# A change to a kernel

A Trainium2 kernel in Tile. Each change is traced through the code before it is run; then its result is given, and at the end why.

## The inputs

From the reference program:

~~~python
D_MODEL = 1024
BATCH = 1
SEQ = 256
DEPTH = 2
GRID_W = 64
CTX_LEN = 256
CHUNK = 128
Q_BLOCK = 128
ROPE_BASE = 10000.0
EPS = 1e-6
BRANCH_DIM = D_MODEL // 2
N_BRANCH = 4
CONV_DIM = BRANCH_DIM
CONV_WIDTH = 31
SSM_INNER = BRANCH_DIM
SSM_HEAD_DIM = 64
SSM_HEADS = SSM_INNER // SSM_HEAD_DIM
SSM_GROUPS = 2
SSM_STATE = 128
SSM_CONV = 5
SSM_XBC = SSM_INNER + 2 * SSM_GROUPS * SSM_STATE
RET_HEADS = 4
RET_QK_DIM = 64
RET_INNER = BRANCH_DIM
RET_V_DIM = RET_INNER // RET_HEADS
MLA_HEADS = 8
MLA_NOPE = 64
MLA_ROPE = 32
MLA_V = BRANCH_DIM // MLA_HEADS
MLA_Q_RANK = 384
MLA_KV_RANK = 256
MLA_INNER = MLA_HEADS * MLA_V
FFN_DIM = ((8 * D_MODEL // 3 + 255) // 256) * 256
IN_SPLITS = (
    2 * CONV_DIM,
    SSM_INNER, SSM_XBC, 2 * SSM_HEADS,
    RET_HEADS * RET_QK_DIM, RET_HEADS * RET_QK_DIM, RET_INNER, RET_INNER,
    MLA_Q_RANK, MLA_KV_RANK, MLA_ROPE,
    N_BRANCH * D_MODEL,
)
N_IN = sum(IN_SPLITS)
kernel_name = 'hybrid_gated_parallel_dit_block'
~~~

The reference program's inputs, by name, type and shape:

~~~text
x: float32 [1, 256, 1024]
c: float32 [1, 1024]
ctx: float32 [1, 256, 1024]
c_ctx: float32 [1024]
w_ada: float32 [2, 1024, 6144]
b_ada: float32 [2, 6144]
norm1_g: float32 [2, 1024]
norm2_g: float32 [2, 1024]
w_in: float32 [2, 1024, 8880]
conv_w: float32 [2, 31, 512]
conv_b: float32 [2, 512]
conv_ln_g: float32 [2, 512]
conv_ln_b: float32 [2, 512]
ssm_conv_w: float32 [2, 5, 1024]
ssm_conv_b: float32 [2, 1024]
ssm_dt_bias: float32 [2, 2, 8]
ssm_a_log: float32 [2, 2, 8]
ssm_d: float32 [2, 8]
ssm_norm_g: float32 [2, 512]
ret_decay: float32 [2, 2, 4]
ret_gn_g: float32 [2, 512]
ret_gn_b: float32 [2, 512]
mla_q_norm_g: float32 [2, 384]
mla_kv_norm_g: float32 [2, 256]
mla_w_uq: float32 [2, 384, 768]
mla_w_ukv: float32 [2, 256, 1024]
w_branch: float32 [2, 4, 512, 1024]
w_out: float32 [2, 1024, 1024]
w_ffn_in: float32 [2, 1024, 5632]
w_ffn_out: float32 [2, 2816, 1024]
final_norm_g: float32 [1024]
~~~

## The kernel

This version passes the check below. Parts that the changes do not touch are left out, as marked.

~~~python
import itertools
from collections import deque
from contextlib import ExitStack
import numpy as np
import concourse.bass as bass
import concourse.tile as tile
from concourse import mybir
from concourse._compat import with_exitstack
F32 = mybir.dt.float32
F32R = mybir.dt.float32r
I32 = mybir.dt.int32
AF = mybir.ActivationFunctionType
ALU = mybir.AluOpType
AX = mybir.AxisListType
D = 1024
KD = D // 128
SEQ = 256
T = 512
L = 2
GRID_W = 64
EPS = 1e-6
CW = 31
FFN = 2816
KF = FFN // 128
NSLOT = 76
LOOK = 10e3
NMM = 4
FP = ("m", "srm")
ALL = slice(None)
NRAW = 2
GATES = (8, 16)
SIZES = (1024, 512, 1024, 16, 256, 256, 512, 512, 384, 256, 32, 4096)
OFF = {}
_o = 0
for _n, _s in zip(("conv", "z", "xbc", "dt", "rq", "rk", "rv", "rg", "cq", "ckv", "kr", "gate"), SIZES):
    OFF[_n] = _o
    _o += _s
PCOL = {}
_o = 0
for _n, _s in (("n1g", 8), ("n2g", 8), ("bada", 48), ("convw", 4 * CW), ("convb", 4), ("lng", 4), ("lnb", 4),
               ("scw", 40), ("scb", 8), ("ssmd", 4), ("ssmg", 4), ("gng", 4), ("gnb", 4), ("qng", 3), ("kvng", 2),
               ("dtb", 16), ("alog", 16), ("rdec", 8), ("fing", 8)):
    PCOL[_n] = (_o, _s)
    _o += _s
NPAR = _o
CCOL = {}
_o = 0
for _n, _s in (("ident", 128), ("triu", 128), ("tril", 128), ("ones", 128), ("perma", 128), ("permb", 128),
               ("cosr", 256), ("sinr", 256), ("cosm", 256), ("sinm", 256), ("delta", 384), ("adelta", 384)):
    CCOL[_n] = (_o, _s)
    _o += _s
NCON = _o
def ffn_groups(l):
    return [(0, 11), (11, 22)] if l == 0 else [(0, 22)]
def n_blocks():
    return L * (70 * KD + 18 + 16 + 128 + 64 + 3 * KD * KF + 32) + (L - 1) * (64 + 11 * KD)
NGROUP = (n_blocks() + 15) // 16
def ar(o, n=128):
    return np.arange(o, o + n)
def heads(first, n, stride, off, size):
    return np.concatenate([stride * h + off + np.arange(size) for h in range(first, first + n)])
class Slots:
    def __init__(self, pool, n):
        self.pool, self.free, self.of, self.k = pool, deque(range(n)), {}, 0
        self.low = n
        self.half, self.users = {}, {}
    def _slot(self, shape, dtype):
        i = self.free.popleft()
        self.low = min(self.low, len(self.free))
        self.k += 1
        return i, self.pool.tile(shape, dtype, tag=f"s{i}", name=f"u{self.k}", bufs=1)
    def __call__(self, shape, dtype=F32):
        n = int(np.prod(shape[1:]))
        if n > 256:
            i, t = self._slot(shape, dtype)
        else:
            if dtype in self.half:
                i, two = self.half.pop(dtype)
                t = two[0:shape[0], 1, 0:n]
            else:
                i, two = self._slot([128, 2, 256], dtype)
                self.half[dtype] = (i, two)
                t = two[0:shape[0], 0, 0:n]
            if len(shape) == 3:
                t = t.rearrange("p (a b) -> p a b", a=shape[1])
        self.users[i] = self.users.get(i, 0) + 1
        self.of[id(t)] = (i, t)
        return t
    def pair(self, n):
        return self([128, n], F32R), self([128, n], F32R)
    def put(self, *ts):
        for t in ts:
            if isinstance(t, (tuple, list)):
                self.put(*t)
                continue
            i = self.of.pop(id(t))[0]
            self.users[i] -= 1
            if self.users[i] == 0:
                for d, (j, _) in list(self.half.items()):
                    if j == i:
                        del self.half[d]
                self.free.append(i)
@with_exitstack
def trunk(ctx: ExitStack, tc: tile.TileContext, xin: bass.AP, cin: bass.AP, par: bass.AP, con: bass.AP,
          w_ada: bass.AP, wst: bass.AP, out: bass.AP, wlist: list):
    nc = tc.nc
    V, A, G, PE = nc.vector, nc.scalar, nc.gpsimd, nc.tensor
    PS = bass.MemoryType.PSUM
    cpool = ctx.enter_context(tc.tile_pool(name="const", bufs=1))
    ppool = ctx.enter_context(tc.tile_pool(name="par", bufs=2))
    wpool = ctx.enter_context(tc.tile_pool(name="w", bufs=3))
    upool = ctx.enter_context(tc.tile_pool(name="u", bufs=1))
    small = ctx.enter_context(tc.tile_pool(name="small", bufs=4))
    psm = ctx.enter_context(tc.tile_pool(name="psm", bufs=NMM, space=PS))
    psx = ctx.enter_context(tc.tile_pool(name="psx", bufs=8 - NMM, space=PS))
    U = Slots(upool, NSLOT)
    dpool = ctx.enter_context(tc.tile_pool(name="dram", bufs=1, space=bass.MemoryType.DRAM))
    spill = dpool.tile([128, KD, SEQ], F32, name="spill")
    cnt = [0]
    def nm(s):
        cnt[0] += 1
        return f"{s}_{cnt[0]}"
    def mm():
        return psm.tile([128, 512], F32, tag="mm", name=nm("mm"))
    def mx():
        return psx.tile([128, 512], F32, tag="mx", name=nm("mx"))
    def sm(shape, tag, dtype=F32, bufs=2):
        return small.tile(shape, dtype, tag=tag, name=nm(tag), bufs=bufs)
    def width(o):
        n_ = 1
        for d_ in o.shape[1:]:
            n_ *= d_
        return n_
    def stt(o, i0, s, i1, op0, op1):
        clk["dve"] += 65 + 1.17 * width(o)
        V.scalar_tensor_tensor(out=o, in0=i0, scalar=s, in1=i1, op0=op0, op1=op1)
    def tt(o, i0, i1, op):
        clk["dve"] += 65 + 1.1 * width(o)
        V.tensor_tensor(out=o, in0=i0, in1=i1, op=op)
    def red(o, i, op):
        clk["dve"] += 65 + 1.15 * width(i)
        V.tensor_reduce(out=o, in_=i, axis=AX.X, op=op)
    def ts(o, i0, s1, op0, s2=None, op1=None):
        clk["dve"] += 65 + 0.8 * width(o)
        if op1 is None:
            V.tensor_scalar(out=o, in0=i0, scalar1=s1, scalar2=None, op0=op0)
        else:
            V.tensor_scalar(out=o, in0=i0, scalar1=s1, scalar2=s2, op0=op0, op1=op1)
    MUL, ADD, SUB, MAX = ALU.mult, ALU.add, ALU.subtract, ALU.max
    def split(hi, lo, src, scale=None):
        if scale is None:
            A.copy(hi, src)
            tt(lo, src, hi.bitcast(F32), SUB)
        else:
            A.activation(hi, src, AF.Copy, scale=scale)
            stt(lo, src, scale, hi.bitcast(F32), MUL, SUB)
    def mm3(o, ah, al, bh, bl, start, stop):
        clk["pe"] += 1.26 * width(o)
        PE.matmul(o, ah, bh, start=start, stop=False, skip_group_check=True)
        PE.matmul(o, ah, bl, start=False, stop=False, skip_group_check=True)
        PE.matmul(o, al, bh, start=False, stop=stop, skip_group_check=True)
    clk = {"pe": 0.0, "dve": 0.0}
    def mmx(o, a, b, start, stop):
        if len(a) == 2:
            mm3(o, a[0], a[1], b[0], b[1], start, stop)
        else:
            clk["pe"] += 1.68 * width(o)
            PE.matmul(o, a[0], b[0], start=start, stop=stop, skip_group_check=True)
    def mmp(o, c, a, b, start, stop):
        clk["pe"] += 2 * 0.94 * width(b[0])
        for e in range(2):
            r = slice(64 * e, 64 * e + 64)
            PE.matmul(o[r, c], a[:, r], b[e], start=start, stop=stop, tile_position=(0, 64 * e), skip_group_check=True)
    def cut(op, *idx):
        return tuple(t[idx] for t in op)
    def operand(f32, src, shape, scale=None):
        own = id(src) in U.of
        if f32:
            if own and scale is None:
                return (src,)
            t = U(shape)
            if scale is None:
                A.copy(t, src)
            else:
                A.activation(t, src, AF.Copy, scale=scale)
            res = (t,)
        else:
            res = U(shape, F32R), U(shape, F32R)
            split(*res, src, scale)
        if own:
            U.put(src)
        return res
    xs = []
# ... lines 194 to 197 left out
    c_raw = cpool.tile([128, KD, 2], F32, name="c_raw")
    A.dma_start(c_raw, cin)
    nres = CCOL["delta"][0]
    cons = cpool.tile([128, nres], F32, name="cons")
    A.dma_start(cons[:, 0:128], con[:, 0:128])
    def C(n):
        o, s = CCOL[n]
        return cons[:, o:o + s]
    params = []
    for l in range(L):
        t = cpool.tile([128, NPAR], F32, name=f"par{l}")
        A.dma_start(t, par[l])
        params.append(t)
    ident = C("ident")
    cs = cpool.tile([128, KD, 32], F32, name="cs")
    G.memset(cs, 0.0)
    ct = cpool.tile([128, KD, 2], F32, name="ct")
    A.activation(ct, c_raw, AF.Tanh, scale=0.5)
    stt(ct, ct, 1.0, c_raw, ADD, MUL)
    ts(cs[:, :, 0:2], ct, 0.5, MUL)
    AHEAD = 2
    W = {"ahead": AHEAD, "pos": 0, "dma": 0, "split": 0, "raw": {}, "hl": {}}
    def w_ensure(chunk):
        top = min(chunk + W["ahead"], 2 * NGROUP - 1)
        while W["split"] <= top:
            c = W["split"]
            while W["dma"] <= min(c // 2 + NRAW - 1, NGROUP - 1):
                g = W["dma"]
                t = wpool.tile([128, 2048], F32, tag="raw", name=nm("raw"), bufs=NRAW)
                nc.sync.dma_start(t, wst[g])
                W["raw"][g] = t
                W["dma"] += 1
            r = W["raw"][c // 2][:, (c % 2) * 1024:(c % 2 + 1) * 1024]
            hi = wpool.tile([128, 1024], F32R, tag="whi", name=nm("whi"))
            lo = wpool.tile([128, 1024], F32R, tag="wlo", name=nm("wlo"))
            with tc.high_priority():
                split(hi, lo, r)
            W["hl"][c] = (hi, lo)
            if c % 2:
                del W["raw"][c // 2]
            W["hl"].pop(c - 8, None)
            W["split"] += 1
    def w_take(blocks, align=1):
        W["pos"] = (W["pos"] + align - 1) // align * align
        pos = W["pos"]
        wlist.append((pos, blocks))
        W["pos"] += len(blocks)
        return pos
    def w_block(b, n=1):
        w_ensure(b // 8)
        hi, lo = W["hl"][b // 8]
        o = (b % 8) * 128
        return hi[:, o:o + 128 * n], lo[:, o:o + 128 * n]
    def linear(arr, nk, cols, X, N, k0=0, c0=0):
        pos = w_take([(arr, k0 + k, cols) for k in range(nk)])
        ps = mm()
        c = slice(c0, c0 + N)
        for k in range(nk):
            wh, wl = w_block(pos + k)
            mm3(ps[:, c], wh, wl, X[k][0][:, c], X[k][1][:, c], k == 0, k == nk - 1)
        return ps
    def linears_by_stream(specs, X, n):
# ... lines 260 to 263 left out
        for s in range(n):
            c = slice(s * SEQ, (s + 1) * SEQ)
            for i, ps in enumerate(pss):
                for k in range(KD):
                    wh, wl = w_block(pos[i] + k)
# ... lines 269 to 273 left out
    mods = [ppool.tile([128, 48, 2], F32, tag="mod", name=f"mod{l}") for l in range(L)]
    def ada_finish(l, gq, ps):
        sb = U([128, 512])
        A.copy(sb, ps)
        p2 = mx()
        for b in range(4):
            PE.transpose(p2[:, b * 128:(b + 1) * 128], sb[:, b * 128:(b + 1) * 128], ident)
        U.put(sb)
        o, _ = PCOL["bada"]
        bd = params[l][:, o + gq * 16:o + gq * 16 + 16]
        tt(mods[l][:, gq * 16:(gq + 1) * 16, :].rearrange("p (j b) s -> p j b s", j=4),
           p2.rearrange("p (b j m) -> p j b m", b=4, j=4)[:, :, :, 0:2],
           bd.rearrange("p (j b) -> p j b", j=4).unsqueeze(3).to_broadcast([128, 4, 4, 2]), ADD)
    def ada0():
        ps = mx()
        tl = {}
        for k in range(KD):
# ... lines 291 to 294 left out
        for k in range(KD):
            for j in range(4):
                t = tl[k, j]
                PE.matmul(ps[32 * j:32 * j + 32, :], cs[:, k, :], t, start=k == 0, stop=k == KD - 1,
                          tile_position=(0, 32 * j), skip_group_check=True)
                U.put(t)
        ada_finish(0, 0, ps)
    def ada_steps(l, gq):
        ps = mx()
        for k in range(KD):
            t = wpool.tile([128, 2048], F32, tag="raw", name=nm("raw"), bufs=NRAW)
            nc.sync.dma_start(t, w_ada[l, k * 128:(k + 1) * 128, gq * 2048:(gq + 1) * 2048])
            for j in range(4):
                PE.matmul(ps[32 * j:32 * j + 32, :], cs[:, k, :], t[:, j * 512:(j + 1) * 512], start=k == 0,
                          stop=k == KD - 1, tile_position=(0, 32 * j), skip_group_check=True)
            yield
        ada_finish(l, gq, ps)
        yield
    def rsqrt(v, shape):
        y, s, ti = sm(shape, "rs_y"), sm(shape, "rs_s"), sm(shape, "rs_i", I32)
        ts(ti, v.bitcast(I32), 1, ALU.logical_shift_right)
        ts(y.bitcast(I32), ti, -1, MUL, 0x5F3759DF, ADD)
        for _ in range(3):
            stt(s, y, -0.5, y, MUL, MUL)
            tt(s, s, v, MUL)
            stt(y, s, 1.5, y, ADD, MUL)
        return y
    def tok_sums(sums, N):
        nb = N // 128
        r = sm([128, len(sums), nb], "toks")
        for i, s in enumerate(sums):
            p = mx()
            for b in range(nb):
                PE.transpose(p[:, b * 128:(b + 1) * 128], s[:, b * 128:(b + 1) * 128], ident)
            red(r[:, i, :], p[:, :N].rearrange("p (b t) -> p b t", t=128), ADD)
        return r
    def rstd_of(sums, N, n):
        r = tok_sums(sums, N)
        ts(r, r, 1.0 / n, MUL, EPS, ADD)
        return rsqrt(r, [128, len(sums), N // 128])
    def bcast(r, N):
        p = mx()
        for b in range(N // 128):
            PE.matmul(p[:, b * 128:(b + 1) * 128], r[:, b:b + 1].to_broadcast([128, 128]), ident, start=True, stop=True,
                      skip_group_check=True)
        return p
    def sq_add(acc, src, N):
        t = U([128, N])
        A.activation(t[:, :N], src, AF.Square)
        if acc is None:
            return t
        tt(acc[:, :N], acc[:, :N], t[:, :N], ADD)
        U.put(t)
        return acc
    def stats(acc):
        rs = rstd_of([acc], SEQ, D)
        U.put(acc)
        return bcast(rs[:, 0, :], SEQ)
    def modulation(l, gname, ct0):
        o, _ = PCOL[gname]
        a = sm([128, KD, 2], "moda")
        stt(a, mods[l][:, ct0 + 8:ct0 + 16, :], 1.0, params[l][:, o:o + 8].unsqueeze(2).to_broadcast([128, 8, 2]), ADD, MUL)
        return a, mods[l][:, ct0:ct0 + 8, :]
    def norm_apply(hx, src, s, rb, ab):
        c = slice(s * SEQ, (s + 1) * SEQ)
        for k in range(KD):
            y = U([128, SEQ])
            hi, lo = hx[k]
            b = ab[1][:, k, s:s + 1]
            stt(y, src[k][:, c], ab[0][:, k, s:s + 1], rb[:, 0:SEQ], MUL, MUL)
            A.activation(hi[:, c], y, AF.Identity, bias=b)
            stt(lo[:, c], y, b, hi[:, c].bitcast(F32), ADD, SUB)
            U.put(y)
    fill = deque()
    def filler(n=1):
        for _ in range(n):
            while fill:
                try:
                    next(fill[0])
                    break
                except StopIteration:
                    fill.popleft()
    def interleave(lin, mix, lookahead):
        gens, done, alive = {"lin": lin, "mix": mix}, set(), {"lin": True, "mix": True}
        waits = {"lin": None, "mix": None}
        def step(w):
            try:
                r = next(gens[w])
                if r is not None and r.startswith("+"):
                    done.add(r[1:])
                else:
                    waits[w] = r
            except StopIteration:
                alive[w] = False
        while alive["lin"] or alive["mix"]:
            can = {}
            for w in gens:
                if waits[w] in done:
                    waits[w] = None
                can[w] = alive[w] and waits[w] is None
            if can["lin"] and can["mix"]:
                step("mix" if clk["dve"] + lookahead < clk["pe"] else "lin")
            elif can["lin"]:
                step("lin")
            else:
                assert can["mix"], waits
                step("mix")
    accs = [None, None]
    for k in range(KD):
        for s in range(2):
            accs[s] = sq_add(accs[s], xs[k][:, s * SEQ:(s + 1) * SEQ], SEQ)
    rbs = [stats(a_) for a_ in accs]
    ada0()
    fill.append(ada_steps(0, 1))
    fill.append(ada_steps(0, 2))
    ab = modulation(0, "n1g", 0)
    hx = [U.pair(T) for _ in range(KD)]
    for s in range(2):
        norm_apply(hx, xs, s, rbs[s], ab)
    U.put(xs)
    for l in range(L):
        last = l == L - 1
        ns = 1 if last else 2
        N = SEQ * ns
        nb = N // 128
        prm = params[l]
        mod = mods[l]
        fs, fr, fm = (m_ in FP[l] for m_ in "srm")
        def P(n, i=0, w=1):
            o, _ = PCOL[n]
            return prm[:, o + i:o + i + w]
        if not last:
            fill.append(ada_steps(l + 1, 0))
            fill.append(ada_steps(l + 1, 1))
            fill.append(ada_steps(l + 1, 2))
        convw = ppool.tile([128, 4 * CW], F32, tag="convw", name=nm("convw"))
        ts(convw, P("convw", 0, 4 * CW), 0.5, MUL)
        dpar = ppool.tile([128, 24], F32, tag="dpar", name=nm("dpar"))
        ts(dpar[:, 0:4], P("ssmd", 0, 4), 0.5, MUL)
        ts(dpar[:, 4:8], P("ssmg", 0, 4), 0.5, MUL)
        ts(dpar[:, 8:12], P("lnb", 0, 4), 0.5, MUL)
        na = ppool.tile([128, 16], F32, tag="na", name=nm("na"))
        A.activation(na, P("alog", 0, 16), AF.Exp)
        ts(na, na, -1.0, MUL)
        lg = ppool.tile([128, 4, 8], F32, tag="lg", name=nm("lg"))
        A.activation(lg[:, 0, :], P("rdec", 0, 8), AF.Exp)
        ts(lg[:, 1, :], lg[:, 0, :], -256.0, MUL)
        ts(lg[:, 2, :], lg[:, 0, :], -1.0, MUL)
        br, R, E = {}, {}, {}
        def win(name, i, n, cols=None):
            return linear(("w_in", l), KD, ar(OFF[name] + 128 * i) if cols is None else cols, hx, n)
        def silu2(ps_, n):
            t_ = U([128, n])
            A.activation(t_[:, :n], ps_[:, :n], AF.Tanh, scale=0.5)
            stt(t_[:, :n], t_[:, :n], 1.0, ps_[:, :n], ADD, MUL)
            return t_
        def taps(dst, src, n, w0, nt, b):
            s_ = n // SEQ
            dv, sv = (t_[:, :n].rearrange("p (s t) -> p s t", s=s_) for t_ in (dst, src))
            h_ = nt // 2
            ts(dst[:, :n], src[:, :n], w0(h_), MUL, b, ADD)
            yield
            for d in [x for m in range(1, h_ + 1) for x in (m, -m)]:
                a_, b_ = max(0, -d), SEQ - max(0, d)
                stt(dv[:, :, a_:b_], sv[:, :, a_ + d:b_ + d], w0(h_ + d), dv[:, :, a_:b_], MUL, ADD)
                yield
        def lin():
            misc_cols = np.full(128, -1)
            misc_cols[0:16] = ar(OFF["dt"], 16)
            misc_cols[64:96] = ar(OFF["kr"], 32)
            def zs():
                for i in range(4):
                    R["z", i] = silu2(win("z", i, N), N)
                    yield f"+z{i}"
                    filler()
            warm = [("misc", misc_cols)] + [(c, ar(OFF["xbc"] + 128 * c)) for c in (0, 1)]
            if last:
                yield from zs()
            pss = linears_by_stream([(("w_in", l), cols) for _, cols in warm], hx, 2)
            R["misc"], R["xbc", 0], R["xbc", 1] = (U([128, 512]) for _ in range(3))
            for t, ps in zip((R["misc"], R["xbc", 0], R["xbc", 1]), pss):
                A.copy(t, ps)
            yield "+misc"
            yield "+xbc0"
            yield "+xbc1"
            for g in range(2):
                for c in (2 * g, 2 * g + 1, 4 + g, 6 + g):
# ... lines 482 to 485 left out
                    R["xbc", c] = U([128, n])
                    A.copy(R["xbc", c][:, :n], ps[:, :n])
                    yield f"+xbc{c}"
                    filler()
            for name, nt, n, gn in (("ckv", 2, T, "kvng"), ("cq", 3, N, "qng")):
                a_ = None
                for i in range(nt):
                    ps = win(name, i, n)
                    t = U([128, n])
                    A.copy(t[:, :n], ps[:, :n])
                    a_ = sq_add(a_, t[:, :n], n)
                    R[name, i] = t
                    filler()
                    yield None
                R[name] = rank_norm(name, nt, n, gn, a_)
                yield f"+{name}"
            if not last:
                yield from zs()
            for i in range(4):
                pa = win("conv", i, N)
                pg = win("conv", 4 + i, N)
                t = U([128, N])
                A.activation(t[:, :N], pg[:, :N], AF.Tanh, scale=0.5)
                stt(t[:, :N], t[:, :N], 1.0, pa[:, :N], ADD, MUL)
                R["gated", i] = t
                yield f"+gated{i}"
                filler()
            for name, n in (("rk", T), ("rq", N)):
                for i in range(2):
                    ps = win(name, i, n)
                    R[name, i] = U([128, n])
                    A.copy(R[name, i][:, :n], ps[:, :n])
                    yield f"+{name}{i}"
                    filler()
            pos = w_take([(("w_in", l), k, ar(OFF["rv"] + 128 * m)) for k in range(KD) for m in range(4)], 8)
            pv = [mm(), mm(), mm(), mx()] if NMM == 3 else [mm() for _ in range(4)]
            for k in range(KD):
                wh, wl = w_block(pos + 4 * k, 4)
# ... lines 524 to 527 left out
            for b in range(4):
                m, t = sm([128, 4], "vmean"), U([128, 512])
                pvv = pv[b].rearrange("p (h v) -> p h v", h=4)
                red(m, pvv, ADD)
                ts(m, m, 1.0 / 128, MUL)
                tt(t.rearrange("p (h v) -> p h v", h=4), pvv, m.unsqueeze(2).to_broadcast([128, 4, 128]), SUB)
                R["rv", b] = operand(fr, t, [128, 512])
            yield "+rv"
# ... lines 536 to 541 left out
            def gate(ahead):
                while todo and len(gates) < ahead:
                    i_, f_ = todo.popleft()
                    pg = win("gate", 8 * i_ + f_, N)
                    t_ = U([128, N])
                    A.activation(t_[:, :N], pg[:, :N], AF.Tanh, scale=0.5)
                    gates.append(t_)
                    yield
# ... lines 550 to 581 left out
        def ssm():
# ... lines 583 to 636 left out
            drow = dpool.tile([16, 768], F32, tag="drow", name=nm("drow"))
# ... lines 638 to 754 left out
        def rope(X, perm, cname, sname):
            p_ = mx()
            PE.matmul(p_[:, :SEQ], C(perm), X[:, :SEQ], start=True, stop=True)
            t_ = U([128, SEQ])
            tt(t_[:, :SEQ], p_[:, :SEQ], C(sname), MUL)
            tt(X[:, :SEQ], X[:, :SEQ], C(cname), MUL)
            tt(X[:, :SEQ], X[:, :SEQ], t_[:, :SEQ], ADD)
            U.put(t_)
        def ret():
            rk, rq = [], []
            for name, n, lst in (("rk", T, rk), ("rq", N, rq)):
                for i in range(2):
                    yield f"{name}{i}"
                    X = R.pop((name, i))
# ... lines 769 to 837 left out
            yield "+br2"
        def rank_norm(name, nt, n, gname, a_):
            rs_ = rstd_of([a_], n, 128 * nt)
            U.put(a_)
# ... lines 842 to 851 left out
        def mla():
# ... lines 853 to 876 left out
            def softmax(p, n):
                m, sm1, pe = sm([128, n], f"smx{n}"), sm([128, n], f"sms{n}"), U([128, 512])
                red(m, p.rearrange("p (b t) -> p b t", b=n), MAX)
                ts(m, m, -sc, MUL)
                for b in range(n):
                    c_ = slice(b * 512 // n, (b + 1) * 512 // n)
                    A.activation(pe[:, c_], p[:, c_], AF.Exp, scale=sc, bias=m[:, b:b + 1], accum_out=sm1[:, b:b + 1])
                V.reciprocal(sm1, sm1)
                for b in range(n):
                    c_ = slice(b * 512 // n, (b + 1) * 512 // n)
                    A.activation(pe[:, c_], pe[:, c_], AF.Copy, scale=sm1[:, b:b + 1])
                return pe
            def first(kt, qt):
                px = []
                for lb in range(2):
                    qs = slice(lb * 128, (lb + 1) * 128)
                    p = mx()
                    mmx(p, cut(qt, ALL, qs), kt, True, True)
                    px.append(softmax(p, 1))
                if ns == 2:
                    p = mx()
                    for lb in range(2):
                        qs = slice(SEQ + lb * 128, SEQ + (lb + 1) * 128)
                        mmx(p[:, lb * SEQ:(lb + 1) * SEQ], cut(qt, ALL, qs), cut(kt, ALL, slice(SEQ, T)), True, True)
                    px.append(softmax(p, 2))
                U.put(kt, qt)
                return px
            def second(px):
                pt = []
                for srcs in ([(px[0], 0), (px[1], 0)], [(px[0], 256), (px[1], 256)],
                             [(px[-1], 0), (px[-1], 256)])[:1 + ns]:
                    p = mx()
                    for k2 in range(2):
                        for lb, (t_, o) in enumerate(srcs):
                            PE.transpose(p[:, k2 * SEQ + lb * 128:k2 * SEQ + (lb + 1) * 128],
                                         t_[:, o + k2 * 128:o + (k2 + 1) * 128], ident)
                    pt.append(operand(True, p, [128, 512])[0])
                U.put(px)
                return pt
            def third(pr, pts):
                vs = slice(pr * 128, (pr + 1) * 128)
                py = mx()
                for kb in range(4):
                    js = slice((kb % 2) * SEQ, (kb % 2 + 1) * SEQ)
# ... lines 921 to 926 left out
                outs.append(U([128, N]))
                A.copy(outs[-1][:, :N], py[:, :N])
            for rt in range(2):
                ps = linear(("mla_w_uq", l), 3, heads(4 * rt, 4, 96, 64, 32), cq, N)
                X = U([128, N])
                A.copy(X[:, :N], ps[:, :N])
                rope(X, "permb", "cosm", "sinm")
                for pr in (2 * rt, 2 * rt + 1):
                    psk = linear(("mla_w_ukv", l), 2, heads(2 * pr, 2, 128, 0, 64), ckv, T)
                    kk = []
                    for e_ in range(2):
                        rows = psk[64 * e_:64 * e_ + 64, :]
                        ko = tuple(U([96, 512], F32 if fm else F32R) for _ in kr)
                        if fm:
                            A.copy(ko[0][0:64, :], rows)
                        else:
                            split(ko[0][0:64, :], ko[1][0:64, :], rows)
                        for t_, s_ in zip(ko, kr):
                            (A if fm else G).dma_start(t_[64:96, :], s_[64:96, :])
# ... lines 946 to 948 left out
                    for e_ in range(2):
                        j = 2 * (pr % 2) + e_
                        qf = U([96, N])
                        A.copy(qf[0:64, :N], psq[64 * e_:64 * e_ + 64, :N])
                        A.copy(qf[64:96, :N], X[32 * j:32 * j + 32, :N])
                        qq.append(operand(fm, qf, [96, N]))
                    for e_ in range(2):
                        yield
                        prev, cur = cur, first(kk[e_], qq[e_])
                        if prev is not None:
                            yield
                            pts.append(second(prev))
                            if e_ == 0:
                                yield
                                third(pr - 1, pts)
                                pts = []
                U.put(X)
            yield
            pts.append(second(cur))
            yield
            third(3, pts)
            U.put(kr, va, ckv, cq)
            br[3] = outs
            yield "+br3"
        def conv(hs):
            for i in (0, 2):
                yield f"gated{i + 1}"
                gens = [taps(hs[i + e_], R["gated", i + e_], N,
                             lambda j, o=(i + e_) * CW: convw[:, o + j:o + j + 1], CW, P("convb", i + e_))
                        for e_ in range(2)]
                for n_, _ in enumerate(zip(*gens)):
                    if n_ % 4 == 3:
                        yield
                U.put(R.pop(("gated", i)), R.pop(("gated", i + 1)))
            t = U([128, N])
            tt(t[:, :N], hs[0][:, :N], hs[1][:, :N], ADD)
            for i in (2, 3):
                tt(t[:, :N], t[:, :N], hs[i][:, :N], ADD)
            m = tok_sums([t], N)
            U.put(t)
            ts(m, m, 1.0 / 512, MUL)
            mb = bcast(m[:, 0, :], N)
            a_ = None
            for i in range(4):
                tt(hs[i][:, :N], hs[i][:, :N], mb[:, :N], SUB)
                a_ = sq_add(a_, hs[i][:, :N], N)
            yield
            rs = rstd_of([a_], N, 512)
            U.put(a_)
            rb = bcast(rs[:, 0, :], N)
            for i in range(4):
                t = U([128, N])
                y = hs[i][:, :N]
                stt(y, y, P("lng", i), rb[:, :N], MUL, MUL)
                A.activation(t[:, :N], y, AF.Tanh, scale=0.5, bias=dpar[:, 8 + i:9 + i])
                A.activation(y, y, AF.Identity, bias=P("lnb", i))
                stt(y, t[:, :N], 1.0, y, ADD, MUL)
                U.put(t)
            br[0] = hs
            yield "+br0"
        def mix():
            yield from ssm()
            hs = [U([128, N]) for _ in range(4)]
            yield from mla()
            yield from ret()
            yield from conv(hs)
        clk["dve"] = clk["pe"]
        interleave(lin(), mix(), LOOK)
        mo = R["mo"]
        xs = []
        for k in range(KD):
            t = U([128, N])
            nc.sync.dma_start(t[:, :N], spill[:, k, :] if last else xin[:, k, :])
            xs.append(t)
        def residual(f, ps_, ct0, s):
            c_ = slice(s * SEQ, (s + 1) * SEQ)
            stt(xs[f][:, c_], ps_[:, c_], mod[:, ct0 + f, s:s + 1], xs[f][:, c_], MUL, ADD)
            return xs[f][:, c_]
        def out_by_stream(arr, X, nk, k0, ct0, norm):
            nx = None
            for s in range(ns):
                acc_ = None
                for f in range(8):
                    ps_ = linear(arr, nk, ar(128 * f), X, SEQ, k0, s * SEQ)
                    acc_ = sq_add(acc_, residual(f, ps_, ct0, s), SEQ)
                    filler()
                if norm is None:
                    return acc_
                rb = stats(acc_)
# ... lines 1038 to 1045 left out
        for a, b in grp:
            act = []
            def swi(pa, pg):
                t_, (hi_, lo_) = silu2(pg, N), U.pair(N)
                tt(t_[:, :N], t_[:, :N], pa[:, :N], MUL)
                split(hi_[:, :N], lo_[:, :N], t_[:, :N], 0.5)
                U.put(t_)
                act.append((hi_, lo_))
                filler()
            fin = ("w_ffn_in", l)
            j = a
            if a == 0 and ns == 2:
                pa0, pg0, pa1 = linears_by_stream([(fin, ar(0)), (fin, ar(FFN)), (fin, ar(128))], hx, 2)
                swi(pa0, pg0)
# ... lines 1060 to 1065 left out
            if b < KF:
                for f in range(8):
                    ps = linear(("w_ffn_out", l), b - a, ar(128 * f), act, N, a)
                    for s in range(ns):
                        residual(f, ps, 40, s)
                    filler()
            else:
                U.put(hx)
                while fill and not last:
                    filler()
                r = out_by_stream(("w_ffn_out", l), act, b - a, a, 40, None if last else (l + 1, "n1g", 0))
            U.put(act)
        if last:
            acc = r
        else:
            hx = r
            for k in range(KD):
                nc.sync.dma_start(spill[:, k, :], xs[k][:, 0:SEQ])
            U.put(xs)
    rs = rstd_of([acc], SEQ, D)
    rb = bcast(rs[:, 0, :], SEQ)
    for k in range(KD):
        y = U([128, SEQ])
        o, _ = PCOL["fing"]
        stt(y[:, :SEQ], xs[k][:, :SEQ], params[0][:, o + k:o + k + 1], rb[:, :SEQ], MUL, MUL)
        nc.sync.dma_start(out[:, k, :], y[:, :SEQ])
    assert W["pos"] <= 16 * NGROUP
    print("slots left at the fullest:", U.low) if DEBUG else None
DEBUG = False
def _tiles(a):
    return np.ascontiguousarray(a.reshape(-1, 128).T)
def _constants():
    c = np.zeros((128, NCON), np.float32)
    def put(n, v):
        o, s = CCOL[n]
        c[:, o:o + s] = v
    i = np.arange(128)
    put("ident", np.eye(128))
    put("triu", i[:, None] <= i[None, :])
    put("tril", i[:, None] >= i[None, :])
    put("ones", 1.0)
    for n, half in (("perma", 32), ("permb", 16)):
        p = np.zeros((128, 128), np.float32)
# ... lines 1109 to 1114 left out
    for suf, rot in (("r", 64), ("m", 32)):
        rows = SEQ // GRID_W
        row = np.repeat(np.arange(rows, dtype=np.float32), GRID_W)
        col = np.tile(np.arange(GRID_W, dtype=np.float32), rows)
# ... lines 1119 to 1127 left out
def _params(inp):
    p = np.zeros((L, 128, NPAR), np.float32)
    for l in range(L):
        def put(n, v):
            o, s = PCOL[n]
            p[l][:, o:o + s] = v
        put("n1g", _tiles(inp["norm1_g"][l]))
        put("n2g", _tiles(inp["norm2_g"][l]))
        put("bada", _tiles(inp["b_ada"][l]))
        put("convw", inp["conv_w"][l].T.reshape(4, 128, CW).transpose(1, 0, 2).reshape(128, -1))
        put("convb", _tiles(inp["conv_b"][l]))
        put("lng", _tiles(inp["conv_ln_g"][l]))
# ... lines 1140 to 1153 left out
def _stream(inp, wlist):
    w = np.zeros((NGROUP, 128, 16, 128), np.float32)
    for pos, blocks in wlist:
        for i, (arr, k, cols) in enumerate(blocks):
            a = inp[arr[0]]
            for j in arr[1:]:
                a = a[j]
            rows = a[k * 128:(k + 1) * 128]
            g, b = divmod(pos + i, 16)
            ok = cols >= 0
            if ok.all() and (np.diff(cols) == 1).all():
                w[g, :, b, :] = rows[:, cols[0]:cols[0] + 128]
            else:
                w[g, :, b, ok] = rows[:, cols[ok]].T
    return w.reshape(NGROUP, 128, 2048)
def kernel(**inputs):
    import concourse.bacc as _bacc
    from concourse.bass_utils import run_bass_kernel_spmd as _run
    inp = {k: np.asarray(v) for k, v in inputs.items()}
    xt = np.concatenate([inp["x"][0].T, inp["ctx"][0].T], axis=1)
    arrays = {
        "xin": np.ascontiguousarray(xt.reshape(KD, 128, T).transpose(1, 0, 2)),
        "cin": np.ascontiguousarray(np.stack([inp["c"][0], inp["c_ctx"]], axis=-1).reshape(KD, 128, 2).transpose(1, 0, 2)),
        "par": _params(inp),
        "con": _constants(),
        "w_ada": np.ascontiguousarray(inp["w_ada"]),
        "wst": (NGROUP, 128, 2048),
    }
    nc = _bacc.Bacc("TRN2", target_bir_lowering=False, num_devices=1)
    args = [nc.dram_tensor(n, getattr(a, "shape", a), F32, kind="ExternalInput").ap() for n, a in arrays.items()]
    args.append(nc.dram_tensor("y_out", (128, KD, SEQ), F32, kind="ExternalOutput").ap())
    wlist = []
    with tile.TileContext(nc, schedule_with_timeline_sim=True) as tc:
        trunk(tc, *args, wlist)
    arrays["wst"] = _stream(inp, wlist)
    r = _run(nc, [arrays], core_ids=[0])
    y = np.asarray(r.results[0]["y_out"])
    return np.ascontiguousarray(y.transpose(1, 0, 2).reshape(D, SEQ).T).reshape(1, SEQ, D)
~~~

## The check

Each version is built for the chip and then run in the instruction-level simulator with its race detector on. The run must end, and the outputs must be finite and agree with the reference within bounds. A version can fail by a data race, a semaphore race, a deadlock, NaN or inf, wrong values, a read of memory that it has not written, or a refusal by the build. The simulator fills memory that was never written with NaN and refuses most reads of bytes that still belong to an earlier tile. Tile gives a tile its slot at its first write; tiles of one tag take their slots in the order in which the code first writes them, while other ready work may be reordered; a deadlock over slots is found when the kernel is built. The race detector takes semaphore waits and drains, with what follows from them, as order. Queue order serves between TensorE's matmuls and transposes, except in the row-tile case below; on another engine it does not order a compute instruction's write after an earlier compute instruction's read, whatever the distance. It also counts as data races, when nothing orders them, two engines on one PSUM bank and 32-partition quadrant, reads included; two matmuls from different row tiles of one tiling mode into one bank and quadrant; and two Pool instructions in which different Q7 cores both read or both write the same 16 partitions, the cores being counted from each operand's start partition. A wait on an engine's compute instruction covers its earlier compute instructions. Most reads of SBUF or PSUM bytes last written under another tensor's name are refused, padding included.

## Change 1, to the kernel above

~~~diff
--- before.py
+++ after.py
@@ -23,11 +23,17 @@
 FFN = 2816
 KF = FFN // 128
 NSLOT = 76
-LOOK = 10e3
+LOOK = 5e3
 NMM = 4
 FP = ("m", "srm")
 ALL = slice(None)
 NRAW = 2
+PACE = 1.5
+HS = 'br1'
+PIN = 1
+LATE = 0
+CONV = 'br2'
+CSTEP = 2
 GATES = (8, 16)
 SIZES = (1024, 512, 1024, 16, 256, 256, 512, 512, 384, 256, 32, 4096)
 OFF = {}
@@ -104,7 +110,34 @@
 def trunk(ctx: ExitStack, tc: tile.TileContext, xin: bass.AP, cin: bass.AP, par: bass.AP, con: bass.AP,
           w_ada: bass.AP, wst: bass.AP, out: bass.AP, wlist: list):
     nc = tc.nc
-    V, A, G, PE = nc.vector, nc.scalar, nc.gpsimd, nc.tensor
+    V, G = nc.vector, nc.gpsimd
+    class A:
+        dma_start = nc.scalar.dma_start
+        @staticmethod
+        def activation(o, *a, **k):
+            clk["act"] += 130 + 0.85 * width(o)
+            nc.scalar.activation(o, *a, **k)
+        @staticmethod
+        def copy(o, i):
+            clk["act"] += 130 + 0.85 * width(o)
+            nc.scalar.copy(o, i)
+    who = {"now": 0, "last": None}
+    class PE:
+        @staticmethod
+        def _place(i):
+            if who["now"] and PIN:
+                if who["last"] is not None:
+                    tc.add_manual_dep(i.ins, who["last"].ins.name,
+                                      mybir.DependencyInfo(mybir.DependencyClass.NoSync, mybir.DependencyReason.DATA),
+                                      reason="no sooner than its place in the program")
+            else:
+                who["last"] = i
+        @staticmethod
+        def matmul(*a, **k):
+            PE._place(nc.tensor.matmul(*a, **k))
+        @staticmethod
+        def transpose(*a, **k):
+            PE._place(nc.tensor.transpose(*a, **k))
     PS = bass.MemoryType.PSUM
     cpool = ctx.enter_context(tc.tile_pool(name="const", bufs=1))
     ppool = ctx.enter_context(tc.tile_pool(name="par", bufs=2))
@@ -133,10 +166,10 @@
         return n_
     def stt(o, i0, s, i1, op0, op1):
         clk["dve"] += 65 + 1.17 * width(o)
-        V.scalar_tensor_tensor(out=o, in0=i0, scalar=s, in1=i1, op0=op0, op1=op1)
+        return V.scalar_tensor_tensor(out=o, in0=i0, scalar=s, in1=i1, op0=op0, op1=op1)
     def tt(o, i0, i1, op):
         clk["dve"] += 65 + 1.1 * width(o)
-        V.tensor_tensor(out=o, in0=i0, in1=i1, op=op)
+        return V.tensor_tensor(out=o, in0=i0, in1=i1, op=op)
     def red(o, i, op):
         clk["dve"] += 65 + 1.15 * width(i)
         V.tensor_reduce(out=o, in_=i, axis=AX.X, op=op)
@@ -150,7 +183,7 @@
     def split(hi, lo, src, scale=None):
         if scale is None:
             A.copy(hi, src)
-            tt(lo, src, hi.bitcast(F32), SUB)
+            return tt(lo, src, hi.bitcast(F32), SUB)
         else:
             A.activation(hi, src, AF.Copy, scale=scale)
             stt(lo, src, scale, hi.bitcast(F32), MUL, SUB)
@@ -159,7 +192,7 @@
         PE.matmul(o, ah, bh, start=start, stop=False, skip_group_check=True)
         PE.matmul(o, ah, bl, start=False, stop=False, skip_group_check=True)
         PE.matmul(o, al, bh, start=False, stop=stop, skip_group_check=True)
-    clk = {"pe": 0.0, "dve": 0.0}
+    clk = {"pe": 0.0, "dve": 0.0, "act": 0.0}
     def mmx(o, a, b, start, stop):
         if len(a) == 2:
             mm3(o, a[0], a[1], b[0], b[1], start, stop)
@@ -231,7 +264,7 @@
             hi = wpool.tile([128, 1024], F32R, tag="whi", name=nm("whi"))
             lo = wpool.tile([128, 1024], F32R, tag="wlo", name=nm("wlo"))
             with tc.high_priority():
-                split(hi, lo, r)
+                W["last"] = split(hi, lo, r)
             W["hl"][c] = (hi, lo)
             if c % 2:
                 del W["raw"][c // 2]
@@ -321,17 +354,18 @@
         return y
     def tok_sums(sums, N):
         nb = N // 128
-        r = sm([128, len(sums), nb], "toks")
-        for i, s in enumerate(sums):
-            p = mx()
-            for b in range(nb):
-                PE.transpose(p[:, b * 128:(b + 1) * 128], s[:, b * 128:(b + 1) * 128], ident)
-            red(r[:, i, :], p[:, :N].rearrange("p (b t) -> p b t", t=128), ADD)
-        return r
+        p = mx()
+        for i, tiles in enumerate(sums):
+            for j, t in enumerate(tiles):
+                for b in range(nb):
+                    PE.matmul(p[:, i * nb + b:i * nb + b + 1], t[:, b * 128:(b + 1) * 128], C("ones")[:, 0:1],
+                              start=j == 0, stop=j == len(tiles) - 1, skip_group_check=True)
+        return p[:, 0:len(sums) * nb].rearrange("p (i b) -> p i b", b=nb)
     def rstd_of(sums, N, n):
-        r = tok_sums(sums, N)
-        ts(r, r, 1.0 / n, MUL, EPS, ADD)
-        return rsqrt(r, [128, len(sums), N // 128])
+        shape = [128, len(sums), N // 128]
+        r = sm(shape, "toks")
+        ts(r, tok_sums(sums, N), 1.0 / n, MUL, EPS, ADD)
+        return rsqrt(r, shape)
     def bcast(r, N):
         p = mx()
         for b in range(N // 128):
@@ -341,11 +375,12 @@
     def sq_add(acc, src, N):
         t = U([128, N])
         A.activation(t[:, :N], src, AF.Square)
-        if acc is None:
-            return t
-        tt(acc[:, :N], acc[:, :N], t[:, :N], ADD)
-        U.put(t)
-        return acc
+        acc = acc or []
+        if len(acc) < 2:
+            return acc + [t]
+        tt(acc[0][:, :N], acc[0][:, :N], acc[1][:, :N], ADD)
+        U.put(acc[1])
+        return [acc[0], t]
     def stats(acc):
         rs = rstd_of([acc], SEQ, D)
         U.put(acc)
@@ -374,10 +409,20 @@
                     break
                 except StopIteration:
                     fill.popleft()
-    def interleave(lin, mix, lookahead):
-        gens, done, alive = {"lin": lin, "mix": mix}, set(), {"lin": True, "mix": True}
-        waits = {"lin": None, "mix": None}
-        def step(w):
+    def interleave(lin, others, lookahead):
+        gens, done = [lin, *others], set()
+        mixed = clk["pe"]
+        alive, waits, steps = set(range(len(gens))), [None] * len(gens), [0] * len(gens)
+        while alive:
+            can = [w for w in sorted(alive) if waits[w] is None or waits[w] in done]
+            assert can, waits
+            w = min(can, key=lambda w_: steps[w_] if w_ else -1)
+            if len(can) > 1 and w == 0 and max(clk["dve"], mixed) + lookahead < clk["pe"]:
+                w = min(can[1:], key=lambda w_: steps[w_])
+            waits[w] = None
+            steps[w] += 1
+            before = clk["dve"], clk["act"]
+            who["now"] = w
             try:
                 r = next(gens[w])
                 if r is not None and r.startswith("+"):
@@ -385,20 +430,11 @@
                 else:
                     waits[w] = r
             except StopIteration:
-                alive[w] = False
-        while alive["lin"] or alive["mix"]:
-            can = {}
-            for w in gens:
-                if waits[w] in done:
-                    waits[w] = None
-                can[w] = alive[w] and waits[w] is None
-            if can["lin"] and can["mix"]:
-                step("mix" if clk["dve"] + lookahead < clk["pe"] else "lin")
-            elif can["lin"]:
-                step("lin")
-            else:
-                assert can["mix"], waits
-                step("mix")
+                alive.remove(w)
+            if w:
+                mixed = max(mixed, clk["dve"]) if PACE == 0 else \
+                    mixed + PACE * max(clk["dve"] - before[0], clk["act"] - before[1])
+        who["now"] = 0
     accs = [None, None]
     for k in range(KD):
         for s in range(2):
@@ -448,6 +484,10 @@
             A.activation(t_[:, :n], ps_[:, :n], AF.Tanh, scale=0.5)
             stt(t_[:, :n], t_[:, :n], 1.0, ps_[:, :n], ADD, MUL)
             return t_
+        def late(i):
+            tc.add_manual_dep(i.ins, W["last"].ins.name,
+                              mybir.DependencyInfo(mybir.DependencyClass.NoSync, mybir.DependencyReason.DATA),
+                              reason="no sooner than its place in the program")
         def taps(dst, src, n, w0, nt, b):
             s_ = n // SEQ
             dv, sv = (t_[:, :n].rearrange("p (s t) -> p s t", s=s_) for t_ in (dst, src))
@@ -456,7 +496,9 @@
             yield
             for d in [x for m in range(1, h_ + 1) for x in (m, -m)]:
                 a_, b_ = max(0, -d), SEQ - max(0, d)
-                stt(dv[:, :, a_:b_], sv[:, :, a_ + d:b_ + d], w0(h_ + d), dv[:, :, a_:b_], MUL, ADD)
+                i_ = stt(dv[:, :, a_:b_], sv[:, :, a_ + d:b_ + d], w0(h_ + d), dv[:, :, a_:b_], MUL, ADD)
+                if nt == CW and LATE:
+                    late(i_)
                 yield
         def lin():
             misc_cols = np.full(128, -1)
@@ -970,23 +1012,26 @@
             U.put(kr, va, ckv, cq)
             br[3] = outs
             yield "+br3"
-        def conv(hs):
+        def conv():
+            yield HS
+            hs = [U([128, N]) for _ in range(4)]
+            yield CONV
             for i in (0, 2):
                 yield f"gated{i + 1}"
                 gens = [taps(hs[i + e_], R["gated", i + e_], N,
                              lambda j, o=(i + e_) * CW: convw[:, o + j:o + j + 1], CW, P("convb", i + e_))
                         for e_ in range(2)]
                 for n_, _ in enumerate(zip(*gens)):
-                    if n_ % 4 == 3:
+                    if n_ % CSTEP == CSTEP - 1:
                         yield
                 U.put(R.pop(("gated", i)), R.pop(("gated", i + 1)))
             t = U([128, N])
             tt(t[:, :N], hs[0][:, :N], hs[1][:, :N], ADD)
             for i in (2, 3):
                 tt(t[:, :N], t[:, :N], hs[i][:, :N], ADD)
-            m = tok_sums([t], N)
+            m = sm([128, 1, nb], "mean")
+            ts(m, tok_sums([[t]], N), 1.0 / 512, MUL)
             U.put(t)
-            ts(m, m, 1.0 / 512, MUL)
             mb = bcast(m[:, 0, :], N)
             a_ = None
             for i in range(4):
@@ -1008,12 +1053,10 @@
             yield "+br0"
         def mix():
             yield from ssm()
-            hs = [U([128, N]) for _ in range(4)]
             yield from mla()
             yield from ret()
-            yield from conv(hs)
         clk["dve"] = clk["pe"]
-        interleave(lin(), mix(), LOOK)
+        interleave(lin(), [mix(), conv()], LOOK)
         mo = R["mo"]
         xs = []
         for k in range(KD):
@@ -1183,7 +1226,7 @@
     args = [nc.dram_tensor(n, getattr(a, "shape", a), F32, kind="ExternalInput").ap() for n, a in arrays.items()]
     args.append(nc.dram_tensor("y_out", (128, KD, SEQ), F32, kind="ExternalOutput").ap())
     wlist = []
-    with tile.TileContext(nc, schedule_with_timeline_sim=True) as tc:
+    with tile.TileContext(nc) as tc:
         trunk(tc, *args, wlist)
     arrays["wst"] = _stream(inp, wlist)
     r = _run(nc, [arrays], core_ids=[0])
~~~

### Trace

1. Diff in order.
- Constants: LOOK is halved; PACE, HS, PIN, LATE, CONV and CSTEP are new.
- Engine wrappers: `A` counts a clock. `PE` adds NoSync edges through `_place`.
- `stt`, `tt` and unscaled `split` return their instruction; `clk` gains "act"; `W["last"]` is stored.
- `tok_sums`: transposes plus `red` become matmuls against `C("ones")[:, 0:1]` into columns of one "mx" bank, and it returns a PSUM view. `rstd_of` reads that view with `ts`.
- `sq_add`: the accumulator becomes a list of up to two tiles.
- `interleave`: any number of generators. `late` and `taps` get an optional edge.
- `conv` becomes its own generator with its own `hs`; its mean goes to a new tag "mean".
- `mix` loses `hs` and `conv`; `TileContext` loses its timeline argument.

2. Wrappers. `class A` uses `clk` and `width` only inside its methods; both are defined before the first compute call. `dma_start = nc.scalar.dma_start` is a bound method, so it receives no extra self. `PE._place(i)` needs the return value of `nc.tensor.matmul` to carry `.ins`, a use that the printed code did not make before. `late` is reached only with LATE true, and LATE is 0, so those edges are never made.

3. PIN edges. Can an edge from a mix matmul to `who["last"]` make a cycle? `who["last"]` is set only while `who["now"]` is 0, so it is an instruction already traced. Every such edge runs from a later instruction to an earlier one in program order, on the same engine, so the edges alone close no cycle.

4. `sq_add` by hand for the first norm, one stream, k = 0..7. k=0: `acc or []` is [], and it returns [t0]. k=1: length 1, returns [t0, t1]. k=2: t0 += t1, t1 is put, returns [t0, t2]. k=7: t0 holds squares 0..6, and it returns [t0, t7]. `stats` calls `rstd_of([acc], ...)` and then `U.put(acc)`, which recurses into lists. The slots balance.

5. `tok_sums` operands, first call. `sums` is [[t0, t7]], nb = 2. The stationary operand is `t[:, 0:128]`, F32 in SBUF, and the moving operand is `C("ones")[:, 0:1]`, [128, 1] F32. The output is `p[:, 0:1]`, then `p[:, 1:2]`. With out = lhsT.T @ rhs this gives token sums down the partitions, as intended. The shapes are legal.

6. Who writes the bytes of `C("ones")` before this read? CCOL places ident at 0..127, triu at 128..255, tril at 256..383 and ones at 384..511. `cons` is a fresh cpool tile of nres columns. The only printed write is `A.dma_start(cons[:, 0:128], con[:, 0:128])`, which covers ident alone.

7. Could a left-out line load columns 384..511 before the first use? The first use is in `rbs = [stats(a_) for a_ in accs]`, which comes before `ada0()`. Lines 194 to 197 stand before `cons = cpool.tile(...)`, so they cannot write it. From that tile to the `rbs` line the only left-out lines lie inside function bodies: `linears_by_stream` (260 to 263, 269 to 273) and `ada0` (291 to 294). Neither is called before `rbs`; what does run is `sq_add`, `stats`, `rstd_of`, `tok_sums`, `rsqrt` and `bcast`, all printed. So no write of columns 384..511 precedes the read in program order.

8. What did the old code need there? Old `tok_sums` used `ident`, and `bcast` uses `ident`; both lie within columns 0..127, so loading only those was enough. The new read reaches column 384. A later load, wherever it stands, is traced after this matmul, and Tile's dependency tracking then orders that write behind the read (a WAR edge) and does not move it ahead. The matmul takes bytes of `cons` that were never written, on every schedule. The simulator holds NaN there.

9. Second place in the same function: accumulation. The order is j outside, b inside. j=0, b=0: start=True on column 0. j=0, b=1: start=True on column 1. j=1, b=0: start=False on column 0. The Trainium skill's PSUM page states that a first matmul clears the written-bits of the whole 2 KiB bank over the quadrants it writes, and that two groups open at once in one bank and quadrant cannot both do so. Both columns lie in one bank, on all four quadrants. After j=0, b=1 the bit of column 0 is clear, so j=1, b=0 overwrites: column 0 holds only t7 and loses squares 0..6. Column 1, whose group started last, still has its bit set when j=1, b=1 comes, and adds. TensorE order is program order here, so this is certain too. Were the ones present, tokens 0..127 would get a sum near one eighth of the right one and an rstd about 2.8 times too large. `skip_group_check=True` keeps the group check quiet.

10. `rstd_of`: `ts(r, tok_sums(...), ...)` reads PSUM as its one tensor input and writes SBUF F32. This is legal, with one PSUM input on VectorE.

11. `conv` mean: `sm([128, 1, nb], "mean")` is a new tag with bufs=2 and a few bytes. `[[t]]` has a single j, so each column is one matmul with start and stop. Column 0's data survive the clearing of the bits, because nothing more is added there.

12. `interleave` waits. `conv` yields "br1", then "br2", then gated names. `ret` emits "+br2". The emitter of "+br1" would be in `ssm`, whose lines 583 to 636 and 638 to 754 are left out, so it is not judged. `done` keeps names, so a wait already met passes. `hs` moves to a later allocation; total slot use cannot be formed from the printed lines.

13. Weighing. Two faults are certain on every schedule. The first norm reads `C("ones")` before any write, at the first `stats` call; the overwritten partial sum comes with the following matmuls of the same loop and would give finite but wrong values on its own. The unwritten read is met first, by the very first matmul of `tok_sums`, and its NaN hides the second. The forecast is a failure by a read of never-written memory, which would also show as NaN downstream.

Verdict before the run: it reads memory that it has not written, or goes out of bounds (chance of passing: 3 in 100).

### Result

The version read memory that it had not written, or went out of bounds.

~~~text
RuntimeError: Attempt to read data for sbuf tensor cons_97 (id: 15) accessed memory that's uninitialized
~~~

## Trying a fix

Steps 6 to 8 found this fault: `cons_97` is the `cons` tile, read through `C("ones")` at column 384. A repair must load columns 384 to 511 before `rbs`, without new SBUF space. Step 9's loop order needs mending too: each column's group must end before another starts.

~~~diff
--- before.py
+++ after.py
@@ -234,4 +234,5 @@
     cons = cpool.tile([128, nres], F32, name="cons")
     A.dma_start(cons[:, 0:128], con[:, 0:128])
+    A.dma_start(cons[:, 384:512], con[:, 384:512])
     def C(n):
         o, s = CCOL[n]
@@ -357,6 +358,6 @@
         p = mx()
         for i, tiles in enumerate(sums):
-            for j, t in enumerate(tiles):
-                for b in range(nb):
+            for b in range(nb):
+                for j, t in enumerate(tiles):
                     PE.matmul(p[:, i * nb + b:i * nb + b + 1], t[:, b * 128:(b + 1) * 128], C("ones")[:, 0:1],
                               start=j == 0, stop=j == len(tiles) - 1, skip_group_check=True)
~~~

The new transfer writes the ones before the first norm is traced, so Tile makes its matmuls wait. With `b` outside `j`, each column is complete before the next start clears the bank's bits. A left-out load may write these columns again; it would carry the same values and be ordered behind the earlier reads. No tile is added. The remaining risk is a later fault in left-out callers or the new interleaving, hidden until now; the build already passed. Chance of passing: 85 in 100.

The patched version passed the check.

The run confirms that both hunks together pass; the loop swap was not tested alone, and the patched version was not run on a chip. The patch cures the fault and gives up no part of the change. The two "must" go too far: `[:, 0:1]` reads only column 384, and `start` on the bank's first matmul alone would also keep the sums. The forecast's left-out load is a guess.

## Why change 1 failed

A version can fail by a read of memory that it has not written: that is the check's stated rule, and a load traced later is ordered behind the read. Before the change, `tok_sums` and `bcast` used only `ident`, columns that were loaded.

The results on a chip would be harmed too: the code makes the sums depend on whatever those bytes held.

For the loop order, the rule is that a start clears the written-bits of its whole bank and quadrants; no run showed that loss.

The trace in hindsight. The deciding steps were 6, 7 and 8, which hold. Step 12's remark that `hs` "moves to a later allocation" is not supported: once "+br1" is in `done`, the next step that is not `lin`'s goes to the generator with the fewest steps, which is `conv`, so, if `ssm` emits that name in its left-out lines, `hs` is allocated among the branch steps no later than before, when it followed the end of `ssm`. Step 13's words that the NaN "hides the second" fault miss how the run ended: it stopped at the read itself, before any NaN could spread. A recount agrees with step 9's factor of about 2.8, since t7 is one square of eight. That second fault was hidden by the refusal and never shown by a run; the patched version lacks it, since each column's group finishes before the next starts. That the simulator was reached settles step 2's doubt about `.ins`, and step 12's about "+br1" and slots, which rested on left-out lines.

To carry over. When an operand is swapped for another slice of a constants tile, check that the columns that are read have been written before the earliest use, not merely that the tile exists. When a loop interleaves accumulation groups in one PSUM bank, check which start clears which group's bits.
